# A change to a kernel

A Trainium2 kernel in raw Bass. Each change is traced through the code before it is run; then its result is given, and at the end why.

## The inputs

From the reference program:

~~~python
D_MODEL = 1024
BATCH = 1
SEQ = 512
DEPTH = 1
GRID_W = 64
N_MEM = 256
RMS_EPS = 1e-6
NA_HEADS = 8
NA_HEAD_DIM = 64
NA_WIDTH = NA_HEADS * NA_HEAD_DIM
NA_WIN_R = 8
NA_WIN_C = 16
S5_GROUPS = 16
S5_GROUP_CH = 16
S5_WIDTH = S5_GROUPS * S5_GROUP_CH
S5_STATE = 64
S5_DT_MIN = 1e-3
S5_DT_MAX = 1e-1
XA_HEADS = 4
XA_HEAD_DIM = 64
XA_WIDTH = XA_HEADS * XA_HEAD_DIM
N_BRANCHES = 3
IN_COLS = 3 * NA_WIDTH + S5_WIDTH + XA_WIDTH + N_BRANCHES * D_MODEL
IN_SPLITS = (NA_WIDTH, 2 * NA_WIDTH, 3 * NA_WIDTH, 3 * NA_WIDTH + S5_WIDTH,
             3 * NA_WIDTH + S5_WIDTH + XA_WIDTH)
MOE_GROUPS = 4
MOE_EXPERTS_PER_GROUP = 4
MOE_EXPERTS = MOE_GROUPS * MOE_EXPERTS_PER_GROUP
MOE_TOP_K = 2
MOE_FF = 256
kernel_name = "hybrid_na_s5_memxattn_hmoe_encoder"
~~~

The reference program's inputs, by name, type and shape:

~~~text
x: float32 [1, 512, 1024]
mem: float32 [1, 256, 1024]
norm_mix: float32 [1, 1024]
norm_ffn: float32 [1, 1024]
norm_mem: float32 [1, 1024]
w_in: float32 [1, 1024, 5120]
b_gate: float32 [1, 3072]
na_rpb: float32 [1, 8, 15, 31]
s5_lam_re: float32 [1, 2, 16, 64]
s5_lam_im: float32 [1, 2, 16, 64]
s5_log_dt: float32 [1, 2, 16]
s5_b_re: float32 [1, 2, 16, 64, 16]
s5_b_im: float32 [1, 2, 16, 64, 16]
s5_c_re: float32 [1, 2, 16, 16, 64]
s5_c_im: float32 [1, 2, 16, 16, 64]
s5_d: float32 [1, 256]
s5_w_glu: float32 [1, 256, 512]
w_mem_kv: float32 [1, 1024, 512]
w_br_na: float32 [1, 512, 1024]
w_br_s5: float32 [1, 256, 1024]
w_br_xa: float32 [1, 256, 1024]
w_out: float32 [1, 1024, 1024]
moe_w_coarse: float32 [1, 1024, 4]
moe_b_coarse: float32 [1, 4]
moe_w_fine: float32 [1, 1024, 16]
moe_b_fine: float32 [1, 16]
moe_w_gate: float32 [1, 16, 1024, 256]
moe_w_up: float32 [1, 16, 1024, 256]
moe_w_down: float32 [1, 16, 256, 1024]
final_norm: float32 [1024]
~~~

## The kernel

This version passes the check below. Parts that the changes do not touch are left out, as marked.

~~~python
import math
from contextlib import ExitStack
import concourse.bass as bass
from concourse import mybir
F32, F32R, BF16, I32, U32 = (mybir.dt.float32, mybir.dt.float32r, mybir.dt.bfloat16, mybir.dt.int32,
                             mybir.dt.uint32)
ALU, ACT, AX = mybir.AluOpType, mybir.ActivationFunctionType, mybir.AxisListType
ADD, SUB, MUL = ALU.add, ALU.subtract, ALU.mult
P = 128
D = 1024
KD = D // P
SEQ, GW = 512, 64
ROWS = SEQ // GW
NT = SEQ // P
MEM = 256
NAH, XAH, HD = 8, 4, 64
# ... lines 17 to 23 left out
EPS = 1e-6
# ... lines 25 to 27 left out
C_S5G, C_S5P, C_XAG, C_XAP, C_NAG, C_NAP, C_OUT = 21, 29, 31, 39, 41, 49, 53
NCH = 61
RAW, HL = 6, 2
# ... lines 31 to 35 left out
def tiles_of(c):
    if c < C_MEMK:
        return [("u", c)]
    if c < C_MEMV:
        return [("mk", c - C_MEMK)]
    if c < C_QX:
        return [("mv", c - C_MEMV)]
    if c < C_Q:
        return [("qx", c - C_QX)]
    if c < C_K:
        return [("q", c - C_Q)]
    if c < C_V:
        return [("k", c - C_K)]
    if c < C_GLU:
        return [("v", c - C_V)]
    if c == C_GLU:
        return [("gt", 0), ("gv", 0), ("gt", 1), ("gv", 1)]
    for name, first, proj, per in (("s5", C_S5G, C_S5P, 4), ("xa", C_XAG, C_XAP, 4), ("na", C_NAG, C_NAP, 2)):
        if first <= c < proj:
            turns = TURNS.get(c, ())
            return [(name + "t", j) for j in turns] + [(name + "g", c - first)]
        if proj <= c < proj + 8 // per:
            return [(name + "p", per * (c - proj) + j) for j in range(per)]
    return []
TILES = [t for c in range(NCH) for t in tiles_of(c)]
BY_DVE = ("gv", "s5p", "xap", "nap", "xat", "nat")
def taken(g):
    dve = TILES[g][0] in BY_DVE
    return dve, sum((t[0] in BY_DVE) == dve for t in TILES[:g + 1])
# ... lines 65 to 72 left out
def key_chunks(i):
    lo, n, _ = window(i)
# ... lines 75 to 79 left out
def build(nc, a, out):
    ctx = ExitStack()
    base = (nc.sbuf_base + 63) // 64 * 64
    def at(name, kb, cols, dt=F32):
        return nc.alloc_sbuf_tensor_at(name, [P, cols], dt, offset=base + int(kb * 1024))
    def v(t, off, *dims, p0=0, pn=P):
        first = t[p0:p0 + pn, 0:1]
        return bass.AP(tensor=first.tensor, offset=first.offset + off, ap=[first.ap[0]] + [list(d) for d in dims])
    sems = {}
    def sem(name):
        if name not in sems:
            sems[name] = ctx.enter_context(nc.semaphore(name))
        return sems[name]
# ... lines 93 to 98 left out
    ident = small("ident", P)
# ... lines 100 to 106 left out
    stat = small("stat", 64)
# ... lines 108 to 113 left out
    h_hi, h_lo = at("h_hi", 10.5, KD * SEQ, F32R), at("h_lo", 26.5, KD * SEQ, F32R)
    m_hi, m_lo = at("m_hi", 10.5, KD * SEQ, F32R), at("m_lo", 26.5, KD * SEQ, F32R)
    x_sb = at("x_sb", 42.5, NT * D)
    bat = at("bat", 42.5, 2 * DP * P)
# ... lines 118 to 123 stand in the diff
    vw = at("vw", 114.5, 5 * NAW)
    xa_hi, xa_lo = at("xa_hi", 136.5, 2 * SEQ, F32R), at("xa_lo", 140.5, 2 * SEQ, F32R)
    ctb = at("ctb", 118.5, 2 * DP * 32)
    cn = at("cn", 114.5, 8 * 2 * 64)
# ... lines 128 to 151 left out
    squares = at("squares", R0, 6 * D)
# ... lines 153 to 166 left out
    eraw = at("eraw", E0, 6 * 2048)
# ... lines 168 to 173 left out
    gfin = at("gfin", 87.5, D)
    rt = at("rt", 91.5, 1152)
    selb = at("selb", 96, 4 * NE, BF16)
    rowi = at("rowi", 96.25, 8, I32)
# ... lines 178 to 187 stand in the diff
    h2 = at("h2", R1, NT * D)
    h2T = at("h2T", R1 + 16, KD * SEQ)
    xg = at("xg", R1 + 32, 2 * D)
# ... lines 191 to 196 left out
    h2_dram = nc.dram_tensor("h2_scratch", (SEQ, D), F32, kind="Internal").ap()
# ... lines 198 to 203 left out
    def chunk_src(c):
# ... lines 205 to 224 left out
        if C_NAP <= c < C_OUT:
            return cols(a["w_br_na"][0], 256 * (c - C_NAP), 256)
        half, kp = divmod(c - C_OUT, 4)
        return a["w_out"][0][256 * kp:256 * kp + 256, 512 * half:512 * half + 512].rearrange(
# ... lines 229 to 236 left out
    def unit_dst(kind, slot):
        if kind == 2:
            return [v(eraw, 2048 * slot + D * k, [D, 1], [1, D]) for k in range(2)]
        return [v(eraw, 2048 * slot + FF * j, [2 * FF, 4], [1, FF]) for j in range(2)]
    def counted(ins, name, n=1):
# ... lines 242 to 246 left out
    def pv(b, off, *dims, p0=0, pn=P):
        return v(bank[b], off, *dims, p0=p0, pn=pn)
    def raw32(x):
        return x.bitcast(F32)
    def needed(eng):
        eng.wait_ge(sem("flag"), 1)
        return eng.value_load(flag[0:1, 0:1], min_val=0, max_val=1) > 0
    def newton(x, y, t, link):
        for _ in range(2):
            link(nc.vector.tensor_tensor(t, y, y, MUL))
            link(nc.vector.scalar_tensor_tensor(t, t, -0.5, x, MUL, MUL))
            link(nc.vector.scalar_tensor_tensor(y, t, 1.5, y, ADD, MUL))
    def cmul(eng, link, o, x, y, t):
        eng.tensor_tensor(o[0], x[0], y[0], MUL)
        eng.tensor_tensor(t[0], x[1], y[1], MUL)
        eng.tensor_tensor(o[1], x[0], y[1], MUL)
        link(eng.tensor_tensor(t[1], x[1], y[0], MUL))
        eng.tensor_tensor(o[0], o[0], t[0], SUB)
        link(eng.tensor_tensor(o[1], o[1], t[1], ADD))
# ... lines 266 to 268 left out
    def square(eng, link):
        cmul(eng, link, [s5(20), s5(21)], [s5(18), s5(19)], [s5(18), s5(19)], [s5(22), s5(23)])
        eng.tensor_copy(s5(18), s5(20))
        link(eng.tensor_copy(s5(19), s5(21)))
    def powers_of_b(eng, link, d, h, t):
# ... lines 274 to 276 left out
        y = [v(bb, 512 + 256 * r + 128 * d + 64 * h, [16, 4], [0, 8], [1, 16]) for r in range(2)]
        cmul(eng, link, o, x, y, [v(t, 512 * r, [P, 4], [16, 8], [1, 16]) for r in range(2)])
    def wait_taken(eng, g):
# ... lines 280 to 295 stand in the diff
    @block.sync
    def _(sp):
        for n in range(NT):
            sp.dma_start(v(x_sb, D * n, [1, D]), x_nat[:, n, :]).then_inc(sem(f"x_in{n}"), 16)
        def load(c):
            if c >= RAW:
                sp.wait_ge(sem("w_lo_done"), c - RAW + 1)
            src = chunk_src(c)
            k, n = src.shape[1], src.shape[2]
            sp.dma_start(v(raw, 1024 * (c % RAW), [n, k], [1, n]), src).then_inc(sem(f"w_in{c % RAW}"), 16)
        def rows(w, r, n):
            sp.dma_start(v(prm, 0, [1, P], p0=r, pn=n), w).then_inc(sem("prm_in"), 16)
# ... lines 308 to 314 left out
        sp.dma_start(v(stat, 60, [1, 2], p0=LDT, pn=DP),
                      a["s5_log_dt"][0].rearrange("d (p g) -> (d p) g", g=2)).then_inc(sem("prm_in"), 16)
        load(0)
        sp.dma_start(v(mem_sb, 0, [D, 2], [1, D]), a["mem"][0].rearrange("(n p) d -> p n d", p=P)).then_inc(
            sem("mem_in"), 16)
        load(1)
        for ri, w in enumerate(("s5_c_re", "s5_c_im")):
            src = a[w][0].rearrange("d (h g) c n -> (g c) (d h) n", g=8)
            for twice in range(2):
                sp.dma_start(v(cn, 512 * ri + 64 * twice, [P, 4], [1, 64]), src).then_inc(sem("c_in"), 16)
        for ri, w in enumerate(("s5_b_re", "s5_b_im")):
            sp.dma_start(v(bb, 256 * ri, [CH5, DP], [1, CH5]),
                          a[w][0].rearrange("d (p g) n c -> (g n) (d p) c", g=2)).then_inc(sem("b_in"), 16)
        sp.dma_start(v(lbias, 0, [1, 4]), a["moe_b_coarse"].partition_broadcast(P)).then_inc(sem("lb_in"), 16)
        sp.dma_start(v(lbias, 4, [1, 16]), a["moe_b_fine"].partition_broadcast(P)).then_inc(sem("lb_in"), 16)
        for c in range(2, C_NAG):
            load(c)
        sp.wait_ge(sem("s5_y"), 2)
        sp.dma_start(v(x_sb, 0, [D, NT], [1, D]), x_nat).then_inc(sem("x_again"), 16)
        for c in range(C_NAG, NCH):
            load(c)
        def load_unit(kind, e, slot):
            for dst, src in zip(unit_dst(kind, slot), unit_src(kind, e)):
                sp.dma_start(dst, src).then_inc(sem(f"e_in{slot}"), 16)
        sp.wait_ge(sem("prod"), 24)
        load_unit(0, 0, 0)
        load_unit(1, 0, 1)
        def loads(e, slots, freed):
            for kind, ee, slot, f in ((0, e, slots[0], freed), (1, e, slots[1], freed + 1),
# ... lines 344 to 349 stand in the diff
        load_unit(0, 2, 5)
        sp.wait_ge(sem("e_lo_done"), 1)
        load_unit(1, 2, 0)
        sp.wait_ge(sem("e_lo_done"), 2)
        load_unit(2, 1, 1)
        with sp.Fori(0, 6) as i:
# ... lines 356 to 358 left out
        sp.wait_ge(sem("e_lo_done"), 42)
        load_unit(2, 15, 5)
        with sp.If(needed(sp)):
            with sp.Fori(0, 3) as j:
                with sp.Fori(0, NE) as e:
                    sp.wait_ge(sem("ov_idx"), 16 * (NE * j + e) + 16)
                    for kind in range(3):
                        for dst, src in zip(unit_dst(kind, kind), unit_src(kind, e)):
                            sp.dma_start(dst, src).then_inc(sem("ov_in"), 16)
        for n in range(NT):
            sp.wait_ge(sem("out_ready"), n + 1)
            sp.dma_start(out_nat[:, n, :], v(x_sb, D * n, [1, D])).then_inc(sem("out_done"), 16)
        sp.wait_ge(sem("out_done"), 16 * NT)
    @block.scalar
# ... lines 373 to 381 stand in the diff
        for n in range(NT):
            act.wait_ge(sem(f"x_in{n}"), 16)
            act.activation(v(squares, D * n, [1, D]), v(x_sb, D * n, [1, D]), ACT.Square, accum_out=v(stat, n, [1, 1]))
        act.wait_ge(sem("mem_in"), 16)
        for n in range(2):
            ins = act.activation(v(squares, D * (NT + n), [1, D]), v(mem_sb, D * n, [1, D]), ACT.Square,
                                 accum_out=v(stat, NT + n, [1, 1]))
        ins.then_inc(sem("squares"), 1)
        act.wait_ge(sem("means"), 1)
        act.activation(v(stat, 16, [1, 6]), v(stat, 8, [1, 6]), ACT.Sqrt).then_inc(sem("roots"), 1)
# ... lines 392 to 420 left out
        def take(g):
            kind, m = TILES[g]
            if kind in ("xat", "nat"):
                act.wait_ge(sem("tile"), g + 1)
                dst = xa_hi if kind == "xat" else na_hi
                act.copy(v(dst, SEQ * m, [1, SEQ]), pv(g % 2, 0, [1, SEQ])).then_inc(sem("o_hi"), 1)
# ... lines 427 to 429 left out
            if kind == "u":
                ins = act.copy(v(uT, SEQ * m, [64, 8], [8, 8], [1, 8]), pv(g % 2, 0, [8, 8], [1, 8], [64, 8]))
            elif kind == "mk":
                ins = act.copy(v(kmT, MEM * m, [1, MEM]), pv(g % 2, 0, [1, MEM]))
# ... lines 434 to 461 left out
        def exp(u):
# ... lines 463 to 468 left out
            act.activation(v(pr, 256 * (u % 3), [1, n]), src, ACT.Exp, bias=v(soft, 8 * (u % 8) + 1, [1, 1]),
                           accum_out=v(soft, 8 * (u % 8) + 2, [1, 1])).then_inc(sem("exp"), 1)
# ... lines 471 to 474 left out
                act.wait_ge(sem("pv"), u - 1)
# ... lines 476 to 487 left out
        def take_s5_matrices():
            for q in range(8):
                act.wait_ge(sem("ba_turned"), q + 1)
                act.copy(v(bat, 512 * q, [1, 512]), pv(4 + q % 4, 0, [1, 512])).then_inc(sem("bat_took"), 1)
            act.wait_ge(sem("lags"), 1)
            act.copy(v(stk, 0, [1, 512]), pv(2, 0, [1, 512])).then_inc(sem("lags_took"), 1)
# ... lines 494 to 506 left out
        def take_y():
            act.wait_ge(sem("s5_y"), 2)
            for b in range(2):
                ins = act.copy(v(ypk, 512 * b, [1, 512]), pv(2 + b, 0, [1, 512]))
# ... lines 511 to 521 left out
        for c in range(C_OUT):
# ... lines 523 to 525 left out
            for kind, _ in tiles_of(c):
                if kind[2:] == "g":
                    for _ in range(SLOTS.get(c, 1) - 1):
# ... lines 529 to 543 left out
            if c == 3:
                for q in range(4):
                    act.wait_ge(sem("flipped"), q + 1)
                    for h in range(2):
                        ins = act.copy(v(ez, 512 * q + 256 * h, [8, 32], [1, 8]),
# ... lines 549 to 559 left out
                               scale=math.sqrt(2 / math.pi)).then_inc(sem("gelu_t"), 1)
        for k in range(6, KD):
            merged_hi(k)
        for c in range(C_OUT + 2, NCH):
# ... lines 564 to 588 stand in the diff
            act.wait_ge(sem(f"e_in{j}"), 32 * load)
            if not (isinstance(n, int) and n < 3):
                act.wait_ge(sem("e_used"), n - 2)
            act.copy(v(e_hi[dst], 0, [1, 2048]), v(eraw, 2048 * j, [1, 2048])).then_inc(sem("e_hi_done"), 1)
        def xt_take(e):
            for j in range(2):
                act.wait_ge(sem("xt"), 2 * e + j + 1)
                act.copy(v(xt_hi, 512 * j, [1, 512]), pv(4 + j, 0, [1, 512])).then_inc(sem("xt_hi"), 1)
        def step(e, odd, loads, stored):
            peeled = isinstance(e, int)
            if not peeled or e >= 1:
                act.wait_ge(sem("at"), e)
                act.copy(v(at_hi, 0, [1, 256]), pv(6, 0, [1, 256])).then_inc(sem("at_hi"), 1)
# ... lines 602 to 615 left out
            if not peeled or e >= 1:
# ... lines 617 to 619 left out
                act.copy(v(ysb, 0 if odd else D, [1, 512]), pv(2, 0, [1, 512])).then_inc(sem("y_a"), 1)
# ... lines 621 to 630 left out
        with act.If(needed(act)):
            with act.Fori(0, 3) as j:
                with act.Fori(0, NE) as e:
                    it = NE * j + e + 1
                    act.wait_ge(sem("ov_xt"), it)
                    for b in range(2):
                        ins = act.copy(v(xtf, 512 * b, [1, 512]), pv(4 + b, 0, [1, 512]))
# ... lines 638 to 640 left out
                        sem("ov_tanh"), 1)
                    act.wait_ge(sem("ov_at"), it)
                    act.copy(v(atf, 0, [1, 256]), pv(6, 0, [1, 256])).then_inc(sem("ov_ac"), 1)
                    act.wait_ge(sem("ov_down"), it)
# ... lines 645 to 651 stand in the diff
        def done(ins, name):
            ins.then_inc(sem(name), 1)
            count[name] = count.get(name, 0) + 1
# ... lines 655 to 681 stand in the diff
        def turn_lo(b):
            dve.wait_ge(sem("turn_hi"), b + 1)
            if b < KD:
                o = [[1, ROWS], [ROWS, GW]]
                dve.scalar_tensor_tensor(v(h_lo, SEQ * b, *o), pv(4 + b % 4, 0, [GW, ROWS], [1, GW]),
                                         pcol(GMIX + b), raw32(v(h_hi, SEQ * b, *o)), MUL, SUB).then_inc(
                                             sem("turn_lo"), 1)
            else:
                k = b - KD
                dve.scalar_tensor_tensor(v(mm_lo, MEM * k, [1, MEM]), pv(4 + b % 4, 0, [1, MEM]),
                                         pcol(GMEM + k), raw32(v(mm_hi, MEM * k, [1, MEM])), MUL,
                                         SUB).then_inc(sem("turn_lo"), 1)
# ... lines 694 to 697 left out
        for n in range(2):
            dve.tensor_scalar(v(mem_sb, D * n, [1, D]), v(mem_sb, D * n, [1, D]),
                              v(stat, 24 + NT + n, [1, 1]), None, MUL).then_inc(sem("normed"), 1)
# ... lines 701 to 704 left out
        done(dve.tensor_tensor(s5(3), s5(0), s5(2), MUL), "s5_arg")
        link(dve.tensor_tensor(s5(8), s5(1), s5(2), MUL))
        link(dve.tensor_scalar(s5(9), s5(8), math.pi / 2, None, ADD))
        two = v(s5s, DP * 8, [1, 2 * DP])
        turns, t32 = v(s5s, DP * 10, [1, 2 * DP]), v(s5s, DP * 12, [1, 2 * DP])
        link(dve.tensor_scalar(turns, two, 1 / (2 * math.pi), 12582912.0, MUL, ADD))
        link(dve.tensor_scalar(turns, turns, -12582912.0, None, ADD))
# ... lines 712 to 715 left out
        for c in (c1, c2, c3):
            link(dve.scalar_tensor_tensor(two, turns, -c, two, MUL, ADD))
        link(dve.tensor_scalar(s5(9), s5(9), math.pi / 2, None, ADD))
        link(dve.tensor_scalar(t32, two, 3.1415925, -3.1415925, ALU.min, ALU.max))
        done(dve.tensor_copy(two, t32), "s5_arg")
        def disc():
# ... lines 722 to 728 left out
            dve.tensor_scalar(s5(10), ar, -1.0, None, ADD)
            dve.tensor_tensor(s5(12), s5(0), s5(0), MUL)
            link(dve.tensor_tensor(s5(13), s5(1), s5(1), MUL))
            dve.tensor_tensor(s5(12), s5(12), s5(13), ADD)
# ... lines 733 to 736 left out
            dve.reciprocal(s5(13), s5(12))
            dve.tensor_tensor(s5(14), s5(14), s5(15), ADD)
            link(dve.tensor_tensor(s5(16), s5(16), s5(17), SUB))
# ... lines 740 to 769 left out
        def rotate_out():
            for d in range(2):
# ... lines 772 to 777 left out
                for g2 in range(2):
                    for r, op in ((0, SUB), (1, ADD)):
                        half = dict(p0=64 * g2, pn=64)
# ... lines 781 to 802 left out
        def take(g):
# ... lines 804 to 807 left out
            if kind in ("xat", "nat"):
                dve.wait_ge(sem("o_hi"), m + 1 + (2 if kind == "nat" else 0))
                h_, l_ = (xa_hi, xa_lo) if kind == "xat" else (na_hi, na_lo)
                dve.tensor_tensor(v(l_, SEQ * m, [1, SEQ]), src, raw32(v(h_, SEQ * m, [1, SEQ])), SUB).then_inc(
# ... lines 812 to 814 left out
            if kind == "gv":
                dve.wait_ge(sem("act_took"), taken(g - 1)[1])
                i = v(glui, SEQ * m, [1, SEQ])
                dve.scalar_tensor_tensor(i, v(glut, SEQ * m, [1, SEQ]), 1.0, src, ADD, MUL).then_inc(
# ... lines 819 to 823 left out
                dve.scalar_tensor_tensor(v(s5_lo, SEQ * m, *o), i, 0.5, raw32(v(s5_hi, SEQ * m, *o)), MUL,
                                         SUB).then_inc(sem("s5_lo"), 1)
# ... lines 826 to 830 left out
            dve.scalar_tensor_tensor(part, gate, 1.0, src, ADD, MUL).then_inc(sem("dve_took"), 1)
            dve.wait_ge(sem("dve_took"), taken(g)[1])
            if turn:
                dve.tensor_tensor(acc, acc, part, ADD).then_inc(sem("prod"), 1)
# ... lines 835 to 846 left out
        def smax(u):
# ... lines 848 to 850 left out
            if na:
                _, n, off = window(i)
# ... lines 853 to 860 left out
        def take_o(u):
            na, h, i = unit(u)
            dve.wait_ge(sem("pv"), u + 1)
            link(dve.reciprocal(v(soft, 8 * (u % 8) + 3, [1, 1]), v(soft, 8 * (u % 8) + 2, [1, 1])))
            dst = v(onat, 512 * i + HD * h, [1, HD]) if na else v(onx, 256 * i + HD * h, [1, HD])
            dve.tensor_scalar(dst, pv(6 + u % 2, 0, [1, HD]), v(soft, 8 * (u % 8) + 3, [1, 1]), None,
# ... lines 867 to 872 left out
        def merged_lo(k):
            dve.wait_ge(sem("m_hi"), k + 1)
            o = [[1, GW], [GW, ROWS]]
            dve.scalar_tensor_tensor(v(m_lo, SEQ * k, *o), v(merged, SEQ * k, [ROWS, GW], [1, ROWS]), 0.5,
                                     raw32(v(m_hi, SEQ * k, *o)), MUL, SUB).then_inc(sem("m_lo"), 1)
# ... lines 878 to 880 left out
        for c in range(C_OUT):
# ... lines 882 to 888 left out
            for kind, _ in tiles_of(c):
                if kind[2:] == "g":
                    for _ in range(SLOTS.get(c, 1) - 1):
# ... lines 892 to 919 left out
                gelu()
        for k in range(6, KD):
            merged_lo(k)
# ... lines 923 to 944 stand in the diff
            n = j + 1
            ins = dve.tensor_tensor(v(rt, 80 + j, [16, 20], [4, n]), v(rt, j, [4, 20], [0, n]),
                                    v(rt, 0, [4, 20], [1, n]), ALU.is_gt)
# ... lines 948 to 951 left out
        link(dve.tensor_reduce(v(rt, 400, [1, 80]), v(rt, 80, [4, 80], [1, 4]), AX.X, ADD))
# ... lines 953 to 961 left out
        done(dve.tensor_tensor(v(selb, 0, [1, 64]), m[0], m[1], ADD), "chosen")
# ... lines 963 to 967 left out
        link(dve.tensor_reduce(v(rt, 896, [1, 8]), v(rt, 768, [16, 8], [1, 16]), AX.X, ADD))
        dve.tensor_tensor(v(rt, 960, [4, NT], [1, 4]), v(rt, 0, [20, NT], [1, 4]), v(rt, 908, [1, NT], [0, 4]), SUB)
        done(dve.tensor_tensor(v(rt, 976, [1, NT]), v(rt, 900, [1, NT]), v(rt, 896, [1, NT]), SUB), "route_arg")
        dve.wait_ge(sem("places"), 1)
        dve.wait_ge(sem("iotas"), 1)
        link(dve.scalar_tensor_tensor(v(rt, 768, [16, NT], [1, 16]), pv(6, 0, [16, NT], [1, 16]), float(NE),
                                      v(rt, 1040, [0, NT], [1, 16]), MUL, ADD))
# ... lines 975 to 977 left out
        link(dve.tensor_reduce(v(rt, 1000, [1, 8]), v(rt, 480, [16, 8], [1, 16]), AX.X, ADD))
        done(dve.tensor_copy(v(rowi, 0, [1, 8]), v(rt, 1000, [1, 8])), "rows")
        link(dve.tensor_reduce(v(rt, 1010, [1, 1]), pv(6, 64, [1, 16]), AX.X, ALU.max))
        done(dve.tensor_scalar(v(flag, 0, [1, 1]), v(rt, 1010, [1, 1]), float(CAP), None, ALU.is_gt), "flag")
        dve.wait_ge(sem("route_exp"), 1)
        dve.tensor_reduce(v(rt, 1012, [1, NT]), v(rt, 960, [4, NT], [1, 4]), AX.X, ADD)
        link(dve.tensor_scalar(v(rt, 1016, [1, NT]), v(rt, 976, [1, NT]), 1.0, None, ADD))
        link(dve.tensor_tensor(v(rt, 1012, [1, NT]), v(rt, 1012, [1, NT]), v(rt, 1016, [1, NT]), MUL))
        link(dve.reciprocal(v(wts, 0, [1, NT]), v(rt, 1012, [1, NT])))
        link(dve.tensor_tensor(v(wts, 4, [1, NT]), v(wts, 0, [1, NT]), v(rt, 976, [1, NT]), MUL))
        def unit_lo(n, j, dst):
            dve.wait_ge(sem("e_hi_done"), n + 1)
            dve.tensor_tensor(v(e_lo[dst], 0, [1, 2048]), v(eraw, 2048 * j, [1, 2048]),
                              raw32(v(e_hi[dst], 0, [1, 2048])), SUB).then_inc(sem("e_lo_done"), 1)
        def xt_rest(e):
            for j in range(2):
                dve.wait_ge(sem("xt_hi"), 2 * e + j + 1)
                dve.tensor_tensor(v(xt_lo, 512 * j, [1, 512]), pv(4 + j, 0, [1, 512]),
                                  raw32(v(xt_hi, 512 * j, [1, 512])), SUB).then_inc(sem("xt_lo"), 1)
        def step(e, odd, stored):
            peeled = isinstance(e, int)
            if not peeled or e >= 1:
                dve.wait_ge(sem("at_hi"), e)
                dve.tensor_tensor(v(at_lo, 0, [1, 256]), pv(6, 0, [1, 256]), raw32(v(at_hi, 0, [1, 256])),
                                  SUB).then_inc(sem("at_lo"), 1)
            if not peeled or e < 15:
                unit_lo(3 * e + 2, 5 if odd else 2, 2)
            if not peeled or e < 16:
                b = 1 if odd else 0
                dve.wait_ge(sem("tanh"), e + 1)
                dve.scalar_tensor_tensor(v(act_s, 0, [1, FF]), v(act_t, 0, [1, FF]), 1.0, pv(b, 0, [1, FF]),
                                         ADD, MUL).then_inc(sem("act_s"), 1)
# ... lines 1010 to 1034 left out
        with dve.If(needed(dve)):
            with dve.Fori(0, 3) as j:
                with dve.Fori(0, NE) as e:
                    it = NE * j + e + 1
                    dve.wait_ge(sem("ov_tanh"), it)
                    dve.scalar_tensor_tensor(v(act_s, 0, [1, FF]), v(act_t, 0, [1, FF]), 1.0, pv(0, 0, [1, FF]),
                                             ADD, MUL).then_inc(sem("ov_s"), 1)
# ... lines 1042 to 1061 stand in the diff
            pe.matmul(dst, w[0], x[0], start=first, stop=False)
            pe.matmul(dst, w[0], x[1], start=False, stop=False)
            return pe.matmul(dst, w[1], x[0], start=False, stop=last)
        pe.wait_ge(sem("consts"), 1)
        pe.wait_ge(sem("prm_ready"), 1)
        pe.transpose(pv(0, 0, [1, 98]), v(prm, 0, [1, P], pn=98), v(ident, 0, [1, 98], pn=98)).then_inc(
            sem("prm_turned"), 1)
        def turn(b):
# ... lines 1070 to 1072 left out
            for n in range(NT if b < KD else 2):
                src = v(x_sb, D * n + P * b, [1, P]) if b < KD else v(mem_sb, D * n + P * (b - KD), [1, P])
                ins = pe.transpose(pv(4 + b % 4, P * n, [1, P]), src, v(ident, 0, [1, P]))
            ins.then_inc(sem("turned"), 1)
        def product(g, c, s=0):
            kind, m = TILES[g]
            if g >= 2:
                wait_taken(pe, g - 2)
            w0 = 1024 * (c % HL)
            ws = (w_hi, w_lo)
            if kind in ("xat", "nat"):
# ... lines 1084 to 1086 left out
                for n in range(NT):
                    ins = pe.transpose(pv(g % 2, P * n, [1, P]), v(src, step * n + P * m, [1, P]),
                                       v(ident, 0, [1, P]))
                ins.then_inc(sem("tile"), 1)
                return
            xs, n, wk, wcol = (h_hi, h_lo), SEQ, P, 0
            ks = KD
            if kind in ("mk", "mv"):
                xs, n = (mm_hi, mm_lo), MEM
            elif kind in ("gt", "gv"):
                xs, ks, wk, wcol = (y_hi, y_lo), 2, 512, P * (m + (2 if kind == "gt" else 0))
            elif kind in ("s5p", "xap"):
                if kind == "xap" and m == 0:
                    wait_taken(pe, g_of["xat", 1])
                xs, ks, wk, wcol = ((s5_hi, s5_lo) if kind == "s5p" else (xa_hi, xa_lo)), 2, 512, P * (m % 4)
            elif kind == "nap":
                if m == 0:
                    wait_taken(pe, g_of["nat", 3])
                xs, ks, wk, wcol = (na_hi, na_lo), 4, 256, P * (m % 2)
            for k in range(ks):
# ... lines 1107 to 1110 left out
                ins = split(pv(g % 2, 0, [1, n]), [v(w, w0 + wk * k + wcol, [1, P]) for w in ws],
                            [v(x, n * k, [1, n]) for x in xs], k == 0, k == ks - 1)
# ... lines 1113 to 1179 left out
        def scores(u):
# ... lines 1181 to 1184 left out
            if na:
                if u == XAH * NT:
                    pe.wait_ge(sem("masks"), 1)
                w0, n, off = window(i)
                kind = 0 if i == 0 else 2 if i == NT - 1 else 1
                dst = pv(2 + u % 2, 0, [1, n])
                pe.matmul(dst, v(identb, 0, [1, P]), v(maskb, 256 * kind + off, [1, n]), start=True, stop=False)
                pe.matmul(dst, v(qT, SEQ * (h // 2) + P * i, [1, P], p0=lo64, pn=pn),
                          v(kT, SEQ * (h // 2) + w0, [1, n], p0=lo64, pn=pn), start=False, stop=True).then_inc(
# ... lines 1194 to 1209 left out
        def weighted(u):
# ... lines 1211 to 1214 left out
            for k, (w, n, _) in enumerate(chunks_of(u)):
# ... lines 1216 to 1218 left out
            ins.then_inc(sem("pv"), 1)
# ... lines 1220 to 1229 left out
        for ri in range(2):
            for h in range(4):
                ins = pe.transpose(pv(2 + ri, P * h, [1, P]), v(cn, 512 * ri + P * h, [1, P]), v(ident, 0, [1, P]))
# ... lines 1233 to 1235 left out
        for c in range(C_OUT):
# ... lines 1237 to 1248 left out
            pe.wait_ge(sem("w_lo_done"), c + 1)
            for _ in tiles_of(c):
# ... lines 1251 to 1268 left out
                pe.wait_ge(sem("bias_ready"), 4)
                s5_matrices()
            if c == 9:
# ... lines 1272 to 1306 stand in the diff
            pe.matmul(pv(6, 16 * q, [1, 64 - 16 * q]), v(onesb, 0, [1, P]), v(selb, 0, [1, 64 - 16 * q]),
                      start=False, stop=q == NT - 1)
        for n in range(NT):
# ... lines 1310 to 1312 left out
        def tokens(e, odd, gathered):
# ... lines 1314 to 1316 left out
            for j in range(2):
                for k in range(4):
                    ins = pe.transpose(pv(4 + j, P * k, [1, P]), v(xg, (D if odd else 0) + 512 * j + P * k, [1, P]),
                                       v(ident, 0, [1, P]))
                ins.then_inc(sem("xt"), 1)
        def gate_up(e, n, half, s3, odd):
            pe.wait_ge(sem("e_lo_done"), n + 1)
            for k in range(4):
                kk = 4 * half + k
                ins = split(pv(1 if odd else 0, 0, [1, 512]), [v(x, P * kk, [1, P]) for x in (xt_hi, xt_lo)],
                            [v(w[s3], 512 * k, [1, 512]) for w in (e_hi, e_lo)], kk == 0, kk == KD - 1)
            ins.then_inc(sem("e_used"), 1)
        def step(e, odd, gathered):
# ... lines 1330 to 1339 left out
            if not first:
# ... lines 1341 to 1343 left out
                for k in range(2):
                    ins = pe.transpose(pv(6, P * k, [1, P]), v(act_a, P * k, [1, P]), v(ident, 0, [1, P]))
                ins.then_inc(sem("at"), 1)
# ... lines 1347 to 1350 left out
            if not first:
# ... lines 1352 to 1358 left out
                for n in range(2):
                    for k in range(2):
                        ins = split(pv(2 + n, 0, [1, 512]), [v(x, P * k, [1, P]) for x in (at_hi, at_lo)],
# ... lines 1362 to 1400 left out
    def _(pool):
        count = [0]
        def link(ins):
            ins.then_inc(sem("pool_chain"), 1)
            count[0] += 1
            pool.wait_ge(sem("pool_chain"), count[0])
# ... lines 1407 to 1432 left out
        link(pool.affine_select(out=v(upper, 0, [1, P]), in_=v(upper, 0, [1, P]), compare_op=ALU.is_gt, fill=0.0,
                                base=0, pattern=[[1, P]], channel_multiplier=-1))
# ... lines 1435 to 1448 left out
        for _ in range(3):
# ... lines 1450 to 1488 left out
        for d in range(2):
# ... lines 1490 to 1495 left out
            pool.tensor_tensor(t[0], x[1], y[2], MUL)
            pool.tensor_tensor(o[1], x[0], y[2], MUL)
            link(pool.tensor_tensor(t[1], x[1], y[0], MUL))
# ... lines 1499 to 1512 stand in the diff
            for j in range(2):
                pool.indirect_dma_start(
                    out=tok_dram, out_offset=bass.IndirectOffsetOnAxis(ap=v(rowi, 4 * j + n, [1, 1]), axis=0),
# ... lines 1516 to 1521 left out
        pool.wait_ge(sem("h2_out"), 16 * NT)
        def gather(e):
            pool.indirect_dma_start(out=v(xg, D * (e % 2), [1, D]), out_offset=None, in_=h2_dram,
# ... lines 1525 to 1537 left out
        def last_gathers(src):
            for n in range(NT):
                for j, dst in enumerate((y0, y1)):
                    pool.indirect_dma_start(out=v(dst, D * n, [1, D]), out_offset=None, in_=src,
                                            in_offset=bass.IndirectOffsetOnAxis(ap=v(rowi, 4 * j + n, [1, 1]),
                                                                                axis=0)).then_inc(sem(f"yg{n}"), 16)
        with pool.If(needed(pool)):
            pool.dma_start(ya_dram[0:CAP * NE, :], ye_dram).then_inc(sem("ya_main"), 16)
            with pool.Fori(0, 3) as j:
                with pool.Fori(0, NE) as e:
# ... lines 1548 to 1554 left out
                    pool.indirect_dma_start(out=v(xg, 0, [1, D]), out_offset=None, in_=h2_dram,
# ... lines 1556 to 1584 left out
~~~

## The check

Each version is built for the chip and then run in the instruction-level simulator with its race detector on. The run must end, and the outputs must be finite and agree with the reference within bounds. A version can fail by a data race, a semaphore race, a deadlock, NaN or inf, wrong values, a read of memory that it has not written, or a refusal by the build. The simulator fills memory that was never written with NaN and refuses most reads of bytes that still belong to an earlier tile.

## Change 1, to the kernel above

~~~diff
--- before.py
+++ after.py
@@ -118,6 +118,8 @@
     ca = at("ca", 42.5, 2 * DP * P)
     raw = at("raw", 58.5, RAW * 1024)
     w_hi, w_lo = at("w_hi", 82.5, HL * 1024, F32R), at("w_lo", 90.5, HL * 1024, F32R)
+    wo_hi, wo_lo = at("wo_hi", 114.5, 4 * 1024, F32R), at("wo_lo", 130.5, 4 * 1024, F32R)
+    wp_hi, wp_lo = at("wp_hi", 188.5, 2 * 1024, F32R), at("wp_lo", 196.5, 2 * 1024, F32R)
     mm_hi, mm_lo = at("mm_hi", 98.5, KD * MEM, F32R), at("mm_lo", 106.5, KD * MEM, F32R)
     qT, kT = at("qT", 98.5, 4 * SEQ), at("kT", 106.5, 4 * SEQ)
     na_hi, na_lo = at("na_hi", 98.5, 4 * SEQ, F32R), at("na_lo", 106.5, 4 * SEQ, F32R)
@@ -178,10 +180,10 @@
     toki = at("toki", 96.5, 4, I32)
     idx = at("idx", 96.75, NE, I32)
     flag = at("flag", 97, 1, I32)
-    wcf = at("wcf", 97.25, KD * 20)
+    wcf = at("wcf", 182.5, KD * 20)
     wts = at("wts", 96.0 + 2.0, 8)
     idxo = at("idxo", 98.125, 1, I32)
-    gffb = at("gffb", 186.5, D)
+    gffb = at("gffb", 178.5, D)
     xtf = at("xtf", R1, KD * P)
     atf = at("atf", R1 + 4, 2 * P)
     zi = at("zi", 152.5, 64, I32)
@@ -280,16 +282,19 @@
         dve, n = taken(g)
         eng.wait_ge(sem("dve_took" if dve else "act_took"), n)
     def chunk_used(eng, c):
-        if c < C_OUT:
-            eng.wait_ge(sem("tile"), sum(len(tiles_of(i)) for i in range(c + 1)))
-        else:
-            eng.wait_ge(sem("out_k"), c - C_OUT + 1)
+        eng.wait_ge(sem("tile"), sum(len(tiles_of(i)) for i in range(c + 1)))
+    def parts_of(c):
+        if c < C_OUT + HL:
+            return w_hi, w_lo, 1024 * (c % HL)
+        if c < C_OUT + 6:
+            return wo_hi, wo_lo, 1024 * (c - C_OUT - 2)
+        return wp_hi, wp_lo, 1024 * (c - C_OUT - 6)
     def store_y(pool, e):
         pool.wait_ge(sem("y_a"), e + 1)
         pool.wait_ge(sem("y_d"), e + 1)
         pool.dma_start(ye_dram.rearrange("(s e) d -> s e d", e=NE)[0:P, e, :],
                        v(ysb, D * (e % 2), [1, D])).then_inc(sem(f"y_st{e % 2}"), 16)
-    OUT_BANK = ((2, 3, 4, 5), (6, 7, 0, 1))
+    H2_BANK = (4, 7)
     g_of = {t: g for g, t in enumerate(TILES)}
     turned = [("mv", 0), ("mv", 1), ("v", 0), ("v", 1), ("v", 2), ("v", 3)]
     block = ctx.enter_context(nc.Block())
@@ -344,6 +349,7 @@
                                       (2, e - 1, slots[2], freed + 2)):
                 sp.wait_ge(sem("e_lo_done"), f)
                 load_unit(kind, ee, slot)
+        sp.wait_ge(sem("out_k"), NT)
         load_unit(0, 1, 2)
         load_unit(1, 1, 3)
         load_unit(2, 0, 4)
@@ -373,9 +379,10 @@
     def _(act):
         def hi(c):
             act.wait_ge(sem(f"w_in{c % RAW}"), 16 * (c // RAW + 1))
-            if c >= HL:
+            dst, _, o = parts_of(c)
+            if HL <= c < C_OUT + HL:
                 chunk_used(act, c - HL)
-            act.copy(v(w_hi, 1024 * (c % HL), [1, 1024]), v(raw, 1024 * (c % RAW), [1, 1024])).then_inc(
+            act.copy(v(dst, o, [1, 1024]), v(raw, 1024 * (c % RAW), [1, 1024])).then_inc(
                 sem("w_hi_done"), 1)
         act.wait_ge(sem("stat_set"), 1)
         act.activation(v(stat, 40, [1, 1]), v(stat, 48, [1, 1]), ACT.Sqrt)
@@ -564,25 +571,28 @@
             hi(c)
         act.wait_ge(sem("prod"), 3 * KD)
         act.dma_start(v(gffb, 0, [1, D]), a["norm_ffn"].partition_broadcast(P)).then_inc(sem("gf_in"), 16)
-        act.wait_ge(sem("out_k"), 8)
         act.dma_start(v(wcf, 0, [20, KD], [1, 4]),
                       a["moe_w_coarse"][0].rearrange("(k p) n -> p k n", p=P)).then_inc(sem("wcf_in"), 16)
         act.dma_start(v(wcf, 4, [20, KD], [1, 16]),
                       a["moe_w_fine"][0].rearrange("(k p) n -> p k n", p=P)).then_inc(sem("wcf_in"), 16)
+        def root_mean(k, spare, n):
+            act.wait_ge(sem("x2"), k)
+            act.activation(v(spare, D * n, [1, D]), v(x_sb, D * n, [1, D]), ACT.Square,
+                           accum_out=v(stat, n, [1, 1])).then_inc(sem("squares"), 1)
+            act.wait_ge(sem("means"), 1 + k)
+            act.activation(v(stat, 16 + n, [1, 1]), v(stat, 8 + n, [1, 1]), ACT.Sqrt).then_inc(sem("roots"), 1)
+        def h2_take(n):
+            for j in range(2):
+                act.wait_ge(sem("h2_turned"), 2 * n + j + 1)
+                act.copy(v(h2T, SEQ * 4 * j + P * n, [SEQ, 4], [1, P]), pv(H2_BANK[j], 0, [P, 4], [1, P])).then_inc(
+                    sem("h2_took"), 1)
+        act.activation(v(stat, 41, [1, 1]), v(stat, 48, [1, 1]), ACT.Sqrt)
+        for n in range(NT):
+            root_mean(n + 1, h2, n)
+            if n:
+                h2_take(n - 1)
+        h2_take(NT - 1)
         act.dma_start(v(gfin, 0, [1, D]), a["final_norm"].partition_broadcast(P)).then_inc(sem("gfin_in"), 16)
-        def sums(done, spare):
-            act.activation(v(stat, 41 + done // NT, [1, 1]), v(stat, 48, [1, 1]), ACT.Sqrt)
-            for n in range(NT):
-                act.wait_ge(sem("x2"), done + n + 1)
-                ins = act.activation(v(spare, D * n, [1, D]), v(x_sb, D * n, [1, D]), ACT.Square,
-                                     accum_out=v(stat, n, [1, 1]))
-            ins.then_inc(sem("squares"), 1)
-            act.wait_ge(sem("means"), 2 + done // NT)
-            act.activation(v(stat, 16, [1, NT]), v(stat, 8, [1, NT]), ACT.Sqrt).then_inc(sem("roots"), 1)
-        sums(0, h2T)
-        for b in range(KD):
-            act.wait_ge(sem("h2_turned"), b + 1)
-            act.copy(v(h2T, SEQ * b, [1, SEQ]), pv(b % 4, 0, [1, SEQ])).then_inc(sem("h2_took"), 1)
         act.wait_ge(sem("route_arg"), 1)
         act.activation(v(rt, 960, [1, 20]), v(rt, 960, [1, 20]), ACT.Exp).then_inc(sem("route_exp"), 1)
         def unit_hi(n, j, load, dst):
@@ -645,7 +655,9 @@
                     for b in range(2):
                         ins = act.copy(v(ysb, 512 * b, [1, 512]), pv(2 + b, 0, [1, 512]))
                     ins.then_inc(sem("ov_y"), 1)
-        sums(NT, eraw)
+        act.activation(v(stat, 42, [1, 1]), v(stat, 48, [1, 1]), ACT.Sqrt)
+        for n in range(NT):
+            root_mean(NT + n + 1, eraw, n)
     @block.vector
     def _(dve):
         count = {}
@@ -655,27 +667,24 @@
             dve.wait_ge(sem(name), count[name])
         def link(ins):
             done(ins, "dve_chain")
-        def mean(n, name):
-            link(dve.tensor_scalar(v(stat, 8, [1, n]), v(stat, 0, [1, n]), 1.0 / D, EPS, MUL, ADD))
-            done(dve.tensor_scalar(v(stat, 8, [1, n]), v(stat, 8, [1, n]), 1.0, None, MUL), name)
-        def root(n, k):
+        def inverse_root(k, j, n):
+            dve.wait_ge(sem("squares"), k)
+            done(dve.tensor_scalar(v(stat, 8 + j, [1, n]), v(stat, j, [1, n]), 1.0 / D, EPS, MUL, ADD), "means")
             dve.wait_ge(sem("roots"), k)
-            link(dve.reciprocal(v(stat, 24, [1, n]), v(stat, 16, [1, n])))
-            newton(v(stat, 8, [1, n]), v(stat, 24, [1, n]), v(stat, 32, [1, n]), link)
+            link(dve.reciprocal(v(stat, 24 + j, [1, n]), v(stat, 16 + j, [1, n])))
+            newton(v(stat, 8 + j, [1, n]), v(stat, 24 + j, [1, n]), v(stat, 32 + j, [1, n]), link)
         def lo(c):
             dve.wait_ge(sem("w_hi_done"), c + 1)
-            s = 1024 * (c % HL)
-            dve.tensor_tensor(v(w_lo, s, [1, 1024]), v(raw, 1024 * (c % RAW), [1, 1024]),
-                              raw32(v(w_hi, s, [1, 1024])), SUB).then_inc(sem("w_lo_done"), 1)
+            h_, l_, o = parts_of(c)
+            dve.tensor_tensor(v(l_, o, [1, 1024]), v(raw, 1024 * (c % RAW), [1, 1024]),
+                              raw32(v(h_, o, [1, 1024])), SUB).then_inc(sem("w_lo_done"), 1)
         dve.memset(v(stat, 48, [1, 1]), 1.0).then_inc(sem("stat_set"), 1)
         dve.wait_ge(sem("prm_in"), 16 * 8)
         done(dve.tensor_copy(v(prm, 0, [64, 2], [1, 64], p0=LDT, pn=DP),
                              v(stat, 60, [1, 2], [0, 64], p0=LDT, pn=DP)), "prm_ready")
         dve.wait_ge(sem("prm_turned"), 1)
         done(dve.tensor_copy(v(prt, 0, [1, 98]), pv(0, 0, [1, 98])), "prt_ready")
-        dve.wait_ge(sem("squares"), 1)
-        mean(6, "means")
-        root(6, 1)
+        inverse_root(1, 0, 6)
         for n in range(NT):
             dve.tensor_scalar(v(x_sb, D * n, [1, D]), v(x_sb, D * n, [1, D]), v(stat, 24 + n, [1, 1]), None,
                               MUL).then_inc(sem("normed"), 1)
@@ -923,22 +932,18 @@
         for c in range(C_OUT + 2, NCH):
             lo(c)
         dve.wait_ge(sem("x_again"), 16)
-        for half in range(2):
-            dve.wait_ge(sem("out_k"), 4 * half + 4)
-            for n in range(NT):
-                xs = v(x_sb, D * n + 512 * half, [1, 512])
-                ins = dve.tensor_tensor(xs, pv(OUT_BANK[half][n], 0, [1, 512]), xs, ADD)
-                if half:
-                    ins.then_inc(sem("x2"), 1)
-        dve.wait_ge(sem("squares"), 2)
-        mean(NT, "means")
-        root(NT, 2)
         dve.wait_ge(sem("gf_in"), 16)
         for n in range(NT):
+            dve.wait_ge(sem("out_k"), n + 1)
+            for half in range(2):
+                xs = v(x_sb, D * n + 512 * half, [1, 512])
+                ins = dve.tensor_tensor(xs, pv(2 * (n % 2) + half, 0, [1, 512]), xs, ADD)
+            ins.then_inc(sem("x2"), 1)
+            inverse_root(n + 2, n, 1)
             dve.scalar_tensor_tensor(v(h2, D * n, [1, D]), v(x_sb, D * n, [1, D]), v(stat, 24 + n, [1, 1]),
                                      v(gffb, 0, [1, D]), MUL, MUL).then_inc(sem("h2"), 1)
         lg = v(rt, 0, [20, NT], [1, 20])
-        dve.wait_ge(sem("logits"), 1)
+        dve.wait_ge(sem("logits"), NT)
         dve.wait_ge(sem("lb_in"), 32)
         link(dve.tensor_tensor(lg, pv(5, 0, [20, NT], [1, 20]), v(lbias, 0, [0, NT], [1, 20]), ADD))
         for j in range(4):
@@ -1042,20 +1047,21 @@
                     dve.wait_ge(sem("ov_s"), it)
                     dve.scalar_tensor_tensor(v(act_a, 0, [1, FF]), v(act_s, 0, [1, FF]), 0.5,
                                              pv(0, FF, [1, FF]), MUL, MUL).then_inc(sem("ov_a"), 1)
+        dve.wait_ge(sem("gfin_in"), 16)
+        def finish(n):
+            xs = v(x_sb, D * n, [1, D])
+            inverse_root(NT + n + 2, n, 1)
+            dve.scalar_tensor_tensor(xs, xs, v(stat, 24 + n, [1, 1]), v(gfin, 0, [1, D]), MUL, MUL).then_inc(
+                sem("out_ready"), 1)
         for n in range(NT):
             xs = v(x_sb, D * n, [1, D])
             dve.wait_ge(sem(f"yg{n}"), 32)
             link(dve.scalar_tensor_tensor(xs, v(y0, D * n, [1, D]), v(wts, n, [1, 1]), xs, MUL, ADD))
             dve.scalar_tensor_tensor(xs, v(y1, D * n, [1, D]), v(wts, 4 + n, [1, 1]), xs, MUL, ADD).then_inc(
                 sem("x2"), 1)
-        dve.wait_ge(sem("squares"), 3)
-        mean(NT, "means")
-        root(NT, 3)
-        dve.wait_ge(sem("gfin_in"), 16)
-        for n in range(NT):
-            xs = v(x_sb, D * n, [1, D])
-            dve.scalar_tensor_tensor(xs, xs, v(stat, 24 + n, [1, 1]), v(gfin, 0, [1, D]), MUL, MUL).then_inc(
-                sem("out_ready"), 1)
+            if n:
+                finish(n - 1)
+        finish(NT - 1)
     @block.tensor
     def _(pe):
         def split(dst, w, x, first, last):
@@ -1272,35 +1278,52 @@
                 s5_inputs()
             if c == 14:
                 s5_outputs()
-        for c in range(C_OUT, NCH):
-            half, kp = divmod(c - C_OUT, 4)
-            pe.wait_ge(sem("w_lo_done"), c + 1)
-            if half and kp == 0:
-                wait_taken(pe, len(TILES) - 1)
-            for kk in range(2):
-                k = 2 * kp + kk
-                pe.wait_ge(sem("m_lo"), k + 1)
-                for n in range(NT):
-                    w0 = 1024 * (c % HL) + 512 * kk
-                    ins = split(pv(OUT_BANK[half][n], 0, [1, 512]),
+        def out_tile(n):
+            for c in range(C_OUT, NCH):
+                half, kp = divmod(c - C_OUT, 4)
+                if n == 0:
+                    pe.wait_ge(sem("w_lo_done"), c + 1)
+                h_, l_, o = parts_of(c)
+                for kk in range(2):
+                    k = 2 * kp + kk
+                    if n == 0:
+                        pe.wait_ge(sem("m_lo"), k + 1)
+                    if k == 0 and n >= 2:
+                        pe.wait_ge(sem("x2"), n - 1)
+                    ins = split(pv(2 * (n % 2) + half, 0, [1, 512]),
                                 [v(x, SEQ * k + P * n, [1, P]) for x in (m_hi, m_lo)],
-                                [v(w, w0, [1, 512]) for w in (w_hi, w_lo)], k == 0, k == KD - 1)
+                                [v(w, o + 512 * kk, [1, 512]) for w in (h_, l_)], k == 0, k == KD - 1)
             ins.then_inc(sem("out_k"), 1)
-        pe.wait_ge(sem("x2"), NT)
-        pe.wait_ge(sem("h2"), NT)
-        for b in range(KD):
-            if b >= 4:
-                pe.wait_ge(sem("h2_took"), b - 3)
-            for n in range(NT):
-                ins = pe.transpose(pv(b % 4, P * n, [1, P]), v(h2, D * n + P * b, [1, P]), v(ident, 0, [1, P]))
-            ins.then_inc(sem("h2_turned"), 1)
-        pe.wait_ge(sem("h2_took"), KD)
-        pe.wait_ge(sem("wcf_in"), 32)
-        for n in range(NT):
+        def h2_turn(n):
+            pe.wait_ge(sem("h2"), n + 1)
+            for j in range(2):
+                if n:
+                    pe.wait_ge(sem("h2_took"), 2 * n)
+                for b in range(4):
+                    ins = pe.transpose(pv(H2_BANK[j], P * b, [1, P]), v(h2, D * n + P * (4 * j + b), [1, P]),
+                                       v(ident, 0, [1, P]))
+                ins.then_inc(sem("h2_turned"), 1)
+        def logits(n):
+            pe.wait_ge(sem("h2_took"), 2 * n + 2)
             for k in range(KD):
                 ins = pe.matmul(pv(5, 20 * n, [1, 20]), v(h2T, SEQ * k + P * n, [1, P]), v(wcf, 20 * k, [1, 20]),
                                 start=k == 0, stop=k == KD - 1)
-        ins.then_inc(sem("logits"), 1)
+            ins.then_inc(sem("logits"), 1)
+        wait_taken(pe, len(TILES) - 2)
+        wait_taken(pe, len(TILES) - 1)
+        pe.wait_ge(sem("wcf_in"), 32)
+        out_tile(0)
+        out_tile(1)
+        h2_turn(0)
+        out_tile(2)
+        h2_turn(1)
+        logits(0)
+        out_tile(3)
+        h2_turn(2)
+        logits(1)
+        logits(2)
+        h2_turn(3)
+        logits(3)
         pe.wait_ge(sem("chosen"), 1)
         pe.matmul(pv(6, 0, [1, 64]), v(upper, 0, [1, P]), v(selb, 0, [1, 64]), start=True, stop=False)
         for q in range(1, NT):
@@ -1499,14 +1522,13 @@
             pool.tensor_tensor(o[0], o[0], t[0], ADD)
             link(pool.tensor_tensor(o[1], o[1], t[1], SUB))
         pool.sem_inc(sem("ca_ready"), 1)
-        pool.wait_ge(sem("out_k"), 8)
-        pool.wait_ge(sem("w_lo_done"), NCH)
+        for n in range(NT):
+            pool.wait_ge(sem("h2"), n + 1)
+            pool.dma_start(h2_dram[P * n:P * n + P, :], v(h2, D * n, [1, D])).then_inc(sem("h2_out"), 16)
+        pool.wait_ge(sem("out_k"), NT)
         pool.iota(v(toki, 0, [1, NT]), pattern=[[P, NT]], base=0, channel_multiplier=1)
         link(pool.iota(v(idx, 0, [1, NE]), pattern=[[1, NE]], base=0, channel_multiplier=0))
         pool.tensor_copy(v(rt, 1040, [1, NE]), v(idx, 0, [1, NE])).then_inc(sem("iotas"), 1)
-        for n in range(NT):
-            pool.wait_ge(sem("h2"), n + 1)
-            pool.dma_start(h2_dram[P * n:P * n + P, :], v(h2, D * n, [1, D])).then_inc(sem("h2_out"), 16)
         pool.wait_ge(sem("rows"), 1)
         pool.wait_ge(sem("tok_zero"), 16)
         for n in range(NT):
~~~

### Trace

1. Hunks in order.
 - Allocation: new wo_hi/wo_lo (114.5–130.5, 130.5–146.5) and wp_hi/wp_lo (188.5–196.5, 196.5–204.5). wcf moves 97.25→182.5, gffb 186.5→178.5.
 - `chunk_used` loses its out_k branch; `parts_of` is new; OUT_BANK becomes H2_BANK=(4,7).
 - SP: a wait out_k≥NT before the expert units from slot 2 up.
 - ACT: `hi` uses parts_of; wcf loads lose the out_k wait; per-tile root_mean and h2_take.
 - DVE: inverse_root per tile; `lo` uses parts_of; residual, h2 and finish per tile.
 - PE: out_tile, h2_turn, logits per tile.
 - Pool: h2 stores precede the iotas; wait out_k≥NT; the w_lo_done wait is dropped.

2. Chunk placement. C_OUT=53, HL=2, NCH=61. Chunks 53, 54 go to w_hi slots 1, 0 (53%2=1). Chunks 55–58 go to wo at 1024*(c-55)=0..3072, inside 4096. Chunks 59, 60 go to wp 0, 1024, inside 2048. In `hi`, c=53 waits chunk_used(51) and c=54 waits chunk_used(52); both are below C_OUT, so the tile sums are whole. For c≥55 there is no wait on w slots, and the destinations are fresh ranges. PE reads the same parts_of. Closed.

3. Do wo's bytes (114.5–146.5) still have readers when ACT writes c=55? Prior tenants printed: vw (114.5, to attention's last weighted), ctb 118.5, cn 114.5, xa_hi 136.5–140.5, xa_lo 140.5–144.5. The writes of c≥55 follow ACT's loops `for k in range(6, KD): merged_hi(k)` in program order. merged_hi(7) needs the merged sums, which need prod; the last product nap needs all na heads' pv. vw is read by PE in weighted; pv increments come after those reads, DVE take_o waits pv, and nat transposes follow. xa reads by PE are those of the xap tiles, and the gated acc of xa precedes that of na. Closed, as far as merged_hi's prod wait (in left-out lines) goes; the deciding line `merged` reading the completed acc makes that wait necessary to the before version too. Other tenants at 144.5–146.5 are unprinted.

4. wp (188.5–204.5): R0, E0 and R1 are unprinted. Old gffb stood at 186.5–190.5 and was written after prod≥24, so 188.5–190.5 was free then apart from it; R1-based and E0-based buffers are unprinted in address. Is wp written before prod≥24? In ACT order hi(59) comes after merged_hi(7); the gffb load waits prod≥3*KD after. merged_hi(7) must follow the 24th prod increment, since tile 7's last branch is prod 24. So the same freedom holds at 188.5.. in principle.

5. Who uses wo and wp ranges next? SP issues load_unit(0,0,0) and load_unit(1,0,1) after prod 24: slots 0, 1 of eraw at E0, 16 KiB. Slots 2 and up now wait out_k≥4, which says E0+16 onward overlaps wo or wp. eraw is 6*8=48 KiB. zi sits at 152.5 and gfin at 87.5 over w_hi/w_lo. If E0 = 98.5, slots 0–1 cover 98.5–114.5, exactly up to wo, and 114.5–146.5 holds slots 2–5. That matches wo precisely: 98.5+48=146.5. So E0=98.5 is consistent, and the SP wait closes the wo overwrite: out_k 4 follows PE's last read.

6. With E0=98.5, slots 0–1 overlay na_hi/na_lo, read before prod 24, as before. R1 holds h2 (16 KiB), h2T (16), xg (8): 40 KiB. zi at 152.5 and gffb 178.5 (before 186.5) suggest R1=146.5: h2 146.5–162.5, h2T 162.5–178.5, xg 178.5–186.5. Then old gffb sat just after xg at 186.5, and the new one at 178.5–182.5 sits on xg, with wcf at 182.5–183.125, also on xg. That overlap is deliberate: the first gather writes xg after gffb and wcf are read?

7. Pool gathers: gather(0) waits h2_out≥64 and follows `rows`, tok_zero and idx. `rows` comes from DVE after `places`, after `chosen`, after logits≥NT. logits is incremented by PE's last matmul reading wcf, and DVE waited it, so wcf reads are finished; gffb reads are DVE's own earlier instructions, each signalled by h2 and waited by PE. Gather(0) and gather(1) therefore follow. zi at 152.5, though, lies in h2 if R1=146.5: its tok_zero use came earlier, in unprinted lines, unchanged. Closed.

8. Are wcf/gffb written too early? xg region's earlier tenants at 178.5–183.1: before, gffb at 186.5 waited prod 24, and h2T/xg waited later. wcf lost its out_k≥8 wait but now stands after prod≥24. Is `merged` (8 chunks × 512 = 16 KiB), still read by merged_lo on DVE, in 178.5–194.5? ACT's merged_hi(7) having read it does not order DVE's merged_lo(7). Its address is unprinted. The old gffb in 186.5–190.5 passed the detector while merged_lo(6..7) could run; a merged tile in 178.5–186.5 would be k=0..3 if merged starts there, long read. Further, wp at 188.5 would be k=5.. in that case, and hi(59) comes after w_lo_done-gated raw loads (raw holds 6; chunk 59 needs lo(53) for its load). lo(55) onward come after merged_lo(7) on DVE, and lo(53), lo(54) are earlier. So hi(59) is not ordered behind merged_lo(7) by those. Old h2 at R1 suffices to say little. Open, on unprinted addresses.

9. gfin at 87.5–91.5 lies over w_hi (82.5–90.5) and w_lo (90.5–98.5); rt 91.5–96, selb 96, toki, idx, flag, rowi. The gfin load comes after h2_take(3), which waits h2_turned 8, which on PE follows out_tile(3). PE matmul completion is in order, per the Trainium skill's TensorE page. DVE's rt writes wait logits≥4. Pool's toki/idx and rt 1040 (91.5+4.06) write after out_k≥4. old w_lo_done wait: lo(60) is implied by out_tile(0)'s waits before out_k. wts at 98 written later. Closed.

10. PSUM. out_tile(0) uses banks 0, 1; (1) 2, 3; (2) 0, 1; (3) 2, 3. Entry waits the last two tiles taken, banks 0 and 1. Banks 2, 3 last held scores/y, drained before na turns. n=2 waits x2≥1, issued on half 1 after half 0 on DVE; n=3 waits x2≥2. x2's increment sits on the half-1 add only: DVE queue is strict FIFO. Bank 4/7: attention's pv used 6+u%2, so bank 7 was drained by take_o before nat. h2_turn(n) waits h2_took≥2n, both halves of the previous tile. Bank 5 logits: four groups with start clearing bits of the bank; each group finishes before the next, and data survive. DVE reads after 4.

11. Deadlock walk. PE: tiles 0, 1; h2_turn(0) needs h2≥1: DVE add 0, x2=1, ACT squares 2, means 2, roots 2, newton, h2. root_mean waits means ≥1+k = 2 at k=1; inverse_root(2) increments means to 2. First use gives squares 1, means 1, roots 1, unchanged. ACT then waits x2≥2 for n=1 before h2_take(0): DVE reaches add 1 with out_k 2, already given before h2_turn(0). ACT n=2: x2≥3 needs out_k 3; out_tile(2) precedes h2_turn(1), needing only x2≥1. h2_take(1) after root_mean(2). PE out_tile(3) is preceded by logits(0), needing h2_took 2, i.e. h2_take(0) after root_mean(1): fine; h2_turn(1) needs h2_took 2: fine. ACT root_mean(4) needs out_k 4: out_tile(3) needs x2≥2; fine. h2_turn(2) waits h2_took 4: h2_take(1) comes after root_mean(3 at n=2). No cycle. Counters for finish: NT+n+2=6..9 squares; ACT k=5..8: means 6..9. Matches.

12. SP: out_k≥4 before load_unit(0,1,2), but SP earlier must load all chunks to 60; loads need lo progress only. However the `sp.wait_ge` is placed after `def loads`, executed at top level. ACT's unit_hi comes later. Fine.

13. squares spare in root_mean: `h2` at D*n, then DVE writes h2 n after roots; ordered through squares. stat columns: DVE writes stat 8+n, ACT reads it and writes 16+n; `means` is waited by ACT, and DVE's newton reads 8+j after roots, which follow means. ACT's accum n is waited by squares. Is `stat` 32+n up to 36 against 40–42: distinct. Final finish(n-1) runs after the second accumulate for n; eraw as spare after the experts, as before. ACT's Square into h2 region needs R1 free: before, its first R1 writer was h2T in sums, after x2 as well (then gated by all out_k). Now x2≥1 implies out_tile(0), i.e. m_lo 8, so merged_lo has ended. Good.

14. Weighing. The riskiest access is the wp/gffb write near prod 24 over unprinted tenants at 178.5–204.5, and the end of wp, 204.5 KiB above base, lies under the about 208 KiB usable. Waits dropped are made up for by the fresh ranges of step 2 and the ordering in steps 7, 9, 10 and 11, save what step 8 leaves open. The forecast is that the version passes, with `act.wait_ge(sem("prod"), 3 * KD)` and `sp.wait_ge(sem("out_k"), NT)` as the closing lines.

Verdict before the run: it passes the check (chance of passing: 69 in 100).

### Result

The version passed the check.

## Why change 1 passed

A near version failed with a data race:

~~~text
RaceCondition: Single-core race (core 0)
READ(w_hi_71) without proper synchronization with prior op WRITE(gfin_144) that updates gfin_in to 16, but this READ only waited on gfin_in >= 0. The prior op is SDMA packets on HWDGE queue of Activation (qActDynamicHW) engines 0,1,2,3,4,5,6,7,8,9,10,11,12,13,14,15 (#29 on engine 0).
Prior Instruction I-1261 : ACT DMACopy out=[dt.float32@gfin_144_set:[[1024, 128], [1, 1024]]] in=[dt.float32@in_final_norm_set:[[0, 128], [1, 1024]]] queue=qActDynamicHW mode=Copy oob_is_err=True cce_op=AluOpType.bypass single_packet=False ant_dge_precooked=True  update:S[gfin_in]+=16
[cut]
~~~

From that version to this one:

~~~diff
--- before.py
+++ after.py
@@ -576,5 +576,4 @@
         act.dma_start(v(wcf, 4, [20, KD], [1, 16]),
                       a["moe_w_fine"][0].rearrange("(k p) n -> p k n", p=P)).then_inc(sem("wcf_in"), 16)
-        act.dma_start(v(gfin, 0, [1, D]), a["final_norm"].partition_broadcast(P)).then_inc(sem("gfin_in"), 16)
         def root_mean(k, spare, n):
             act.wait_ge(sem("x2"), k)
@@ -594,4 +593,5 @@
                 h2_take(n - 1)
         h2_take(NT - 1)
+        act.dma_start(v(gfin, 0, [1, D]), a["final_norm"].partition_broadcast(P)).then_inc(sem("gfin_in"), 16)
         act.wait_ge(sem("route_arg"), 1)
         act.activation(v(rt, 960, [1, 20]), v(rt, 960, [1, 20]), ACT.Exp).then_inc(sem("route_exp"), 1)
~~~

It holds because the `gfin` load, which overwrites output weights that every token tile re-reads, is ordered behind their last reader. `gfin` occupies 87.5–91.5 KiB. That covers 3 KiB of `w_hi` slot 1 (86.5–90.5), where `parts_of(53)` puts the first output chunk, and the first KiB of `w_lo` slot 0, chunk 54.

The change makes `out_tile(n)` read every chunk for each of four token tiles, so both slots stay live until `out_tile(3)`.

In the near version the `gfin` load stood right after the `wcf` loads, behind only `act.wait_ge(sem("prod"), 3 * KD)`. The message reports that: the DMA writes `gfin_144`, and a READ of `w_hi_71` "only waited on gfin_in >= 0". The printed part does not name the reader's engine, but the code leaves PE in `out_tile`: before the load, ACT has run `hi(60)`, whose chunk SP loads only after `w_lo_done` 55, so DVE's own reads of both `w_hi` slots in `lo(53)` and `lo(54)` are over.

Here the load follows `h2_take(NT - 1)`. Its second trip waits `h2_turned` for 8, raised by `h2_turn(3)`, which PE issues after `out_tile(3)`. The Trainium skill's TensorE page says matmuls start and complete in program order, so the weight reads have finished. The deciding rule, from the message, is that the DMA write and the read need an ordering wait; the code supplies it. The chip: not run.

The trace in hindsight. Step 9 decided it: it found `gfin` over `w_hi` and `w_lo` and closed it with `h2_turned` 8 behind `out_tile(3)`. The `act.wait_ge(sem("prod"), 3 * KD)` that step 14 names as a closing line does not close this hazard: the near version kept that wait and failed.

Step 11's "h2_take(0) after root_mean(1)" and "h2_take(1) after root_mean(2)" name the call just before each take only if the number is the tile n; counted in k, as in its "root_mean(4)", the calls are k=2 and k=3. No cycle results. Step 13, "stat 32+n up to 36", is inexact: per-tile calls end at column 35, the six-wide first call at 37; both are below 40.

Steps 3–8 rest on left-out addresses (E0=98.5 and R1=146.5 are guesses). Step 7's early `zi` use and step 10's draining of banks 2 and 3 rest on left-out lines; step 10 gives no reason for bank 4. The pass settles step 8's `merged` doubt for the simulator only.

To carry over. When a loop is reordered so that weights are re-read for every output tile, check each later load that shares their bytes: it must wait for the last tile's read, and where a wait is taken away from in front of it, here `out_k` for 8, another must still cover that read.
